# A change to a kernel

A Trainium2 kernel in Tile. Each change is traced through the code before it is run; then its result is given, and at the end why.

## The inputs

From the reference program:

~~~python
D_MODEL = 2048
BATCH = 1
SEQ = 256
DEPTH = 1
HEAD_DIM = 128
ROPE_THETA = 10000.0
Q_BLOCK = 128
NEG_INF = -1e30
FOX_HEADS = 6
NSA_HEADS = 4
CMP_LEN = 32
CMP_STRIDE = 16
CMP_HIDDEN = 256
SLC_LEN = 64
SLC_TOPN = 16
WIN = 512
SLC_FORCE = 1e4
DSA_HEADS = 6
DSA_KV_RANK = 256
IDX_HEADS = 16
IDX_DIM = 64
IDX_TOPK_MAX = 256
D_FF = ((8 * D_MODEL + 3 * 256 - 1) // (3 * 256)) * 256
PLE_DIM = 256
ALPHA = (2 * DEPTH) ** 0.25
BETA = (8 * DEPTH) ** -0.25
IN_COLS = sum(w for _, w in SPLITS)
kernel_name = 'hybrid_fox_nsa_dsa_deepnorm'
_drawn_inputs = setup_inputs
def setup_inputs(seed: int = 0) -> dict:
    key = jax.random.key(seed)
    ks = jax.random.split(key, 24)
    L, D = DEPTH, D_MODEL
    cw = CMP_LEN * HEAD_DIM
    def nrm(k, shape, s):
        return jax.random.normal(k, shape, jnp.float32) * s
    return {
        'x': nrm(ks[0], (BATCH, SEQ, D), 1.0),
        'p': nrm(ks[1], (DEPTH, BATCH, SEQ, PLE_DIM), 1.0),
        'w_in': nrm(ks[2], (L, D, IN_COLS), D ** -0.5),
        'fox_f_bias': 3.0 + nrm(ks[3], (L, FOX_HEADS), 0.5),
        'nsa_pe_k': nrm(ks[4], (L, CMP_LEN, HEAD_DIM), 0.1),
        'nsa_pe_v': nrm(ks[5], (L, CMP_LEN, HEAD_DIM), 0.1),
        'nsa_cmp_k1': nrm(ks[6], (L, cw, CMP_HIDDEN), cw ** -0.5),
        'nsa_cmp_k2': nrm(ks[7], (L, CMP_HIDDEN, HEAD_DIM), CMP_HIDDEN ** -0.5),
        'nsa_cmp_v1': nrm(ks[8], (L, cw, CMP_HIDDEN), cw ** -0.5),
        'nsa_cmp_v2': nrm(ks[9], (L, CMP_HIDDEN, HEAD_DIM), CMP_HIDDEN ** -0.5),
        'dsa_kv_norm': 1.0 + nrm(ks[10], (L, DSA_KV_RANK), 0.02),
        'dsa_kv_up': nrm(ks[11], (L, DSA_KV_RANK, 2 * HEAD_DIM), DSA_KV_RANK ** -0.5),
        'w_br_fox': nrm(ks[12], (L, FOX_HEADS * HEAD_DIM, D), (FOX_HEADS * HEAD_DIM) ** -0.5),
        'w_br_nsa': nrm(ks[13], (L, NSA_HEADS * HEAD_DIM, D), (NSA_HEADS * HEAD_DIM) ** -0.5),
        'w_br_dsa': nrm(ks[14], (L, DSA_HEADS * HEAD_DIM, D), (DSA_HEADS * HEAD_DIM) ** -0.5),
        'w_out': nrm(ks[15], (L, D, D), BETA * D ** -0.5),
        'ln1_g': 1.0 + nrm(ks[16], (L, D), 0.02),
        'ln1_b': nrm(ks[17], (L, D), 0.02),
        'w_ffn_in': nrm(ks[18], (L, D, 2 * D_FF), BETA * D ** -0.5),
        'w_ffn_out': nrm(ks[19], (L, D_FF, D), BETA * D_FF ** -0.5),
        'ln2_g': 1.0 + nrm(ks[20], (L, D), 0.02),
        'ln2_b': nrm(ks[21], (L, D), 0.02),
        'w_ple_in': nrm(ks[22], (L, PLE_DIM, D), BETA * PLE_DIM ** -0.5),
        'w_ple_gate': nrm(ks[23], (L, D, D), D ** -0.5),
    }
def setup_inputs(seed=0):
    import zlib
    import numpy as np
    out = dict(_drawn_inputs(seed))
    spreads = {}
    factors = {'nsa_pe_k': 8.0,
     'nsa_pe_v': 7.818,
     'nsa_cmp_k1': 3.347,
     'nsa_cmp_k2': 3.238,
     'dsa_kv_norm': 8.0,
     'ln1_g': 8.341,
     'ln1_b': 8.123,
     'ln2_g': 8.657,
     'ln2_b': 8.327,
     'fox_f_bias': 3.867}
    for name, (base, spread) in spreads.items():
        noise = np.random.default_rng([zlib.crc32(name.encode()), seed]).standard_normal(out[name].shape)
        drawn = base * np.exp(spread * noise) if base else spread * noise
        out[name] = jnp.asarray(drawn.astype(out[name].dtype))
    for name, factor in factors.items():
        out[name] = (out[name] * factor).astype(out[name].dtype)
    return out
~~~

## The kernel

This version passes the check below. Parts that the changes do not touch are left out, as marked.

~~~python
import math
from contextlib import ExitStack
import numpy as np
import concourse.bass as bass
import concourse.tile as tile
from concourse import mybir
from concourse._compat import with_exitstack
F32 = mybir.dt.float32
F32R = mybir.dt.float32r
AF = mybir.ActivationFunctionType
ALU = mybir.AluOpType
P = 128
S = 256
DM = 2048
KT = DM // P
DFF = 5632
HD = 128
SCALE = HD ** -0.5
ALPHA = 2.0 ** 0.25
NEG = -1e30
BIG = 3e38
NCMP = 15
PSUM = bass.MemoryType.PSUM
# ... lines 24 to 50 left out
def _const_array():
    parts, at = [], 0
    def add(name, a):
        nonlocal at
        full = np.zeros((P, a.shape[1]), np.float32)
        full[: a.shape[0]] = a
        CONST[name] = (at, a.shape[1])
        at += a.shape[1]
        parts.append(full)
    i = np.arange(P)
    causal = np.where(i[None, :] <= i[:, None], 0.0, NEG).astype(np.float32)
    add("ident", np.eye(P, dtype=np.float32))
    add("mask", np.concatenate([causal, np.zeros((P, P), np.float32), causal], 1))
    add("tri", (i[:, None] <= i[None, :]).astype(np.float32))
    def tables(dim):
        inv = np.float32(1.0) / (np.float32(10000.0) ** (np.arange(0, dim, 2, dtype=np.float32) / np.float32(dim)))
        ang = np.arange(S, dtype=np.float32)[:, None] * inv[None, :].astype(np.float32)
        return np.cos(ang).astype(np.float32), np.sin(ang).astype(np.float32)
    c, s = tables(HD)
    for h in range(2):
        add(f"cos{h}", np.concatenate([c[h * P:(h + 1) * P]] * 2, 1))
        add(f"sin{h}", s[h * P:(h + 1) * P])
    ends = np.arange(NCMP) * 16 + 31
    add("cosc", np.concatenate([c[ends]] * 2, 1))
    add("sinc", s[ends])
    c, s = tables(64)
    for h in range(2):
        add(f"icos{h}", np.concatenate([c[h * P:(h + 1) * P]] * 2, 1))
        add(f"isin{h}", s[h * P:(h + 1) * P])
    ok = (ends[None, :] <= np.arange(S)[:, None]).astype(np.float32)
    for h in range(2):
        add(f"cmask{h}", np.where(ok[h * P:(h + 1) * P] > 0, 0.0, NEG).astype(np.float32))
    for h in range(2):
        add(f"cok{h}", ok[h * P:(h + 1) * P])
    add("two", np.concatenate([np.eye(NCMP, dtype=np.float32)] * 2, 0))
    return np.concatenate(parts, 1)
_CONSTS = _const_array()
@with_exitstack
def build(ctx: ExitStack, tc: tile.TileContext, A: dict):
    nc = tc.nc
    PE, DVE, ACT, POOL = nc.tensor, nc.vector, nc.scalar, nc.gpsimd
    keep = ctx.enter_context(tc.tile_pool(name="keep", bufs=1))
    wp = ctx.enter_context(tc.tile_pool(name="wp", bufs=4))
# ... lines 94 to 106 stand in the diff
        ACT.activation(hi, src, AF.Copy)
        DVE.tensor_sub(lo, src, hi.bitcast(F32))
    def weight_group(src, nk, w):
        raw = wp.tile([P, 1024], F32, name="raw", bufs=3)
        hi = wp.tile([P, 1024], F32R, name="whi")
        lo = wp.tile([P, 1024], F32R, name="wlo")
        n = nk * w
        nc.sync.dma_start(raw[:, :n].rearrange("p (k w) -> p k w", k=nk), src)
# ... lines 115 to 143 stand in the diff
            self.t = []
            for pool in pools:
                self.add(pool)
        def add(self, pool):
            self.t.append(tuple(pool.tile([P, 4, S], F32R, name=f"k4{x}", tag="k4") for x in "hl"))
        def __call__(self, k):
            h, l = self.t[k // 4]
            return h[:, k % 4, :], l[:, k % 4, :]
        def put(self, k, n, half, src, hi_from=None):
            h, l = self.t[k // 4]
# ... lines 154 to 193 stand in the diff
            n = src.shape[0]
            h = d // 2
            tb = tm.tile([P, 512], F32, name="rb")
            s3 = src.rearrange("p (n d) -> p n d", n=nh)
            o3 = out.rearrange("p (n d) -> p n d", n=nh)
            b3 = tb[:n, :nh * d].rearrange("p (n d) -> p n d", n=nh)
            DVE.tensor_tensor(o3, s3, bc_heads(cos, nh), op=ALU.mult)
            DVE.tensor_tensor(b3[:, :, :h], s3[:, :, h:], bc_heads(sin, nh), op=ALU.mult)
            DVE.tensor_tensor(b3[:, :, h:], s3[:, :, :h], bc_heads(sin, nh), op=ALU.mult)
            DVE.tensor_sub(o3[:, :, :h], o3[:, :, :h], b3[:, :, :h])
# ... lines 204 to 214 stand in the diff
            p = tm.tile([P, 384], F32, name="p", bufs=3)
# ... lines 216 to 222 stand in the diff
            rr = sm.tile([P, 2], F32, name="rr")
            DVE.reciprocal(rr, rs)
            if gate is not None:
# ... lines 226 to 375 stand in the diff
                    b = blk[j][:, g * 4 + l, :]
# ... lines 377 to 387 stand in the diff
            DVE.tensor_copy(x, pg[:, :32].rearrange("p (n c) -> p n c", n=2)[:, :, :NCMP])
            DVE.tensor_mul(u, x, x)
            DVE.tensor_mul(u, u, x)
            DVE.scalar_tensor_tensor(u, u, 0.044715, x, op0=ALU.mult, op1=ALU.add)
# ... lines 392 to 489 stand in the diff
                if mix is not None:
                    DVE.tensor_add(g[:, h, :], g[:, h, :], mix[:, h, :])
            mix = g
        mixT.add(k4b)
        for h in range(2):
            to_dmajor(mixT, 4 * n, mix[:, h, :], h)
    Y = [[yp.tile([P, 512], F32, name="y") for _ in range(4)] for _ in range(2)]
    mhalf = keep.tile([P, 1], F32, name="mhalf")
    POOL.memset(mhalf, -0.5)
    def residual(n, ps, old, stats):
        for h in range(2):
            DVE.scalar_tensor_tensor(Y[h][n], old(h), ALPHA, ps[h], op0=ALU.mult, op1=ALU.add)
# ... lines 502 to 504 left out
    def params(g, b):
        out = []
        for n in range(4):
            t = g_tile()
            for i, a in enumerate((g, b)):
                nc.gpsimd.dma_start(t[:, i, :], A[a][n * 512:(n + 1) * 512].partition_broadcast(P))
            out.append(t)
        return out
    def layer_norm(stats, gb, T, pool):
        for _ in range(4):
            T.add(pool)
        for h in range(2):
            mv = st.tile([P, 2], F32, name="mv")
            rstd = st.tile([P, 1], F32, name="rstd")
            DVE.bn_aggr(mv, stats[h])
            DVE.tensor_scalar(rstd, mv[:, 1:2], 1e-5, None, op0=ALU.add)
# ... lines 521 to 536 stand in the diff
    hT = Halves()
# ... lines 538 to 544 stand in the diff
        ps = gemm(A["ffn_in"][11 + c], hT, KT, 512)
        actT.add(k4 if 3 <= c < 7 else k4b)
        for h in range(2):
            DVE.tensor_mul(a[:, h, :], a[:, h, :], ps[h])
# ... lines 549 to 555 stand in the diff
    pT = tuple(k4.tile([P, 2, S], F32R, name=f"pT{x}", tag="k4") for x in "hl")
    pr = g_tile()
    nc.sync.dma_start(pr[:, 0, :], A["pT"].rearrange("p k t -> p (k t)"))
# ... lines 559 to 565 stand in the diff
        E.append(e)
# ... lines 567 to 573 stand in the diff
            DVE.tensor_mul(s[:, h, :], s[:, h, :], E[n][:, h, :])
            DVE.tensor_add(s[:, h, :], s[:, h, :], Y[h][n])
            nc.sync.dma_start(A["out"][h, :, n * 512:(n + 1) * 512], s[:, h, :])
def _tiles(w, width):
    k, n = w.shape
    return np.ascontiguousarray(w.reshape(k // P, P, n // width, width).transpose(2, 1, 0, 3))
def _pack(i):
    i = {n: np.asarray(a) for n, a in i.items()}
    w_in = i["w_in"][0]
    d = {}
    for name, cols in CHUNKS.items():
        w = np.concatenate([w_in[:, a:b] for a, b in cols], 1)
        d["att_" + name] = _tiles(w, w.shape[1])[0]
    a, b = _cols("gate")
    d["gate"] = _tiles(w_in[:, a:b], 512)
    for n in ("fox", "nsa", "dsa"):
        d["br_" + n] = _tiles(i["w_br_" + n][0], 512)
    for n in ("out", "ffn_in", "ffn_out", "ple_in", "ple_gate"):
        d["w_out" if n == "out" else n] = _tiles(i["w_" + n][0], 512)
    x = i["x"][0]
    d["x"] = x.reshape(2, P, DM)
    d["xT"] = _tiles(np.ascontiguousarray(x.T), S)[0]
    d["pT"] = _tiles(np.ascontiguousarray(i["p"][0, 0].T), S)[0]
    d["peT"] = np.stack([i["nsa_pe_k"][0].T, i["nsa_pe_v"][0].T], 1)
    d["cmp1"] = np.stack([i[f"nsa_cmp_{n}1"][0].reshape(32, P, 256).transpose(1, 0, 2) for n in "kv"], 0)
    d["cmp2"] = np.stack([i[f"nsa_cmp_{n}2"][0].reshape(2, P, P).transpose(1, 0, 2) for n in "kv"], 1)
    d["kvup"] = i["dsa_kv_up"][0].reshape(2, P, 256).transpose(1, 0, 2)
    for n in ("dsa_kv_norm", "fox_f_bias", "ln1_g", "ln1_b", "ln2_g", "ln2_b"):
        d[n] = i[n][0]
    d["consts"] = _CONSTS
    return {n: np.ascontiguousarray(a) for n, a in d.items()}
def kernel(**inputs):
    import concourse.bacc as bacc
    from concourse.bass_utils import run_bass_kernel_spmd
    nc = bacc.Bacc("TRN2", target_bir_lowering=False, num_devices=1)
    arrays = _pack(inputs)
    A = {n: nc.dram_tensor(n, a.shape, mybir.dt.from_np(a.dtype), kind="ExternalInput").ap() for n, a in arrays.items()}
    A["out"] = nc.dram_tensor("out", (2, P, DM), F32, kind="ExternalOutput").ap()
# ... lines 612 to 615 left out
~~~

## The check

Each version is built for the chip and then run in the instruction-level simulator with its race detector on. The run must end, and the outputs must be finite and agree with the reference within bounds. A version can fail by a data race, a semaphore race, a deadlock, NaN or inf, wrong values, a read of memory that it has not written, or a refusal by the build. The simulator fills memory that was never written with NaN and refuses most reads of bytes that still belong to an earlier tile. Tile gives a tile its slot at its first write; tiles of one tag take their slots in the order in which the code first writes them, while other ready work may be reordered; a deadlock over slots is found when the kernel is built.

## Change 1, to the kernel above

~~~diff
--- before.py
+++ after.py
@@ -94,13 +94,10 @@
     k4 = ctx.enter_context(tc.tile_pool(name="k4", bufs=16))
     gp = ctx.enter_context(tc.tile_pool(name="gp", bufs=5))
     acc = ctx.enter_context(tc.tile_pool(name="acc", bufs=4, space=PSUM))
-    tpp = ctx.enter_context(tc.tile_pool(name="tpp", bufs=2, space=PSUM))
-    scp = ctx.enter_context(tc.tile_pool(name="scp", bufs=2, space=PSUM))
+    scp = ctx.enter_context(tc.tile_pool(name="scp", bufs=4, space=PSUM))
     ident = keep.tile([P, P], F32, name="ident")
     def acc_tile():
         return acc.tile([P, 512], F32, name="acc")
-    def tp_tile():
-        return tpp.tile([P, 512], F32, name="tp")
     def sc_tile():
         return scp.tile([P, 512], F32, name="sc")
     def halves(src, hi, lo):
@@ -115,29 +112,46 @@
         halves(raw[:, :n], hi[:, :n], lo[:, :n])
         v = lambda t: t[:, :n].rearrange("p (k w) -> p k w", k=nk)
         return v(hi), v(lo)
-    def gemm(src, X, kt, w, first=1, last=1):
+    side = []
+    def add(gen, *after):
+        task = {"gen": gen, "after": after, "done": False}
+        side.append(task)
+        return task
+    def tick(n=1, width=2):
+        for _ in range(n):
+            ready = [t for t in side if all(u["done"] for u in t["after"])][:width]
+            if not ready:
+                return False
+            t = ready[0]
+            side.remove(t)
+            try:
+                next(t["gen"])
+                side.insert(min(width - 1, len(side)), t)
+            except StopIteration:
+                t["done"] = True
+        return True
+    def gemm(src, X, kt, w, sizes=(), ticks=1):
         ps = [acc_tile() for _ in range(2)]
         nk = 1
         while nk * 2 * w <= 1024 and nk < 8:
             nk *= 2
-        groups = [(k, min(nk, kt - k)) for k in range(0, kt, nk)]
-        ng = len(groups)
-        sizes = [first] + [1] * (ng - first - last) + [last]
-        at = 0
-        for n in sizes:
+        rest, at = list(sizes), 0
+        while at < kt:
             W = []
-            for k0, nk in groups[at:at + n]:
-                W.append((k0, nk) + weight_group(src[:, k0:k0 + nk, :], nk, w))
-            at += n
+            for n in rest.pop(0) if rest else [nk]:
+                n = min(n, kt - at)
+                W.append((at, n) + weight_group(src[:, at:at + n, :], n, w))
+                at += n
             for half in range(2):
                 o = ps[half][:, :w]
                 c = slice(half * P, (half + 1) * P)
-                for k0, nk, hi, lo in W:
-                    for k in range(k0, k0 + nk):
+                for k0, n, hi, lo in W:
+                    for k in range(k0, k0 + n):
                         xh, xl = X(k)
                         PE.matmul(o, xh[:, c], hi[:, k - k0, :], start=(k == 0), stop=False)
                         PE.matmul(o, xl[:, c], hi[:, k - k0, :], start=False, stop=False)
                         PE.matmul(o, xh[:, c], lo[:, k - k0, :], start=False, stop=(k == kt - 1))
+            tick(ticks)
         return ps
     class Halves:
         def __init__(self, *pools):
@@ -154,40 +168,63 @@
             c = slice(half * P, (half + 1) * P)
             halves(src, h[:, k % 4:k % 4 + n, c], l[:, k % 4:k % 4 + n, c])
     def to_dmajor(X, k0, src, half):
-        tp = tp_tile()
+        tp = sc_tile()
         for i in range(4):
             PE.transpose(tp[:, i * P:(i + 1) * P], src[:, i * P:(i + 1) * P], ident)
         X.put(k0, 4, half, tp.rearrange("p (n t) -> p n t", n=4))
+    def g_tile():
+        return gp.tile([P, 2, 512], F32, name="g", tag="g")
+    def gates(n):
+        G = {}
+        for b, name in enumerate(("fox", "nsa", "dsa")):
+            ps = gemm(A["gate"][b * 4 + n], X, KT, 512)
+            G[name] = g_tile()
+            for h in range(2):
+                ACT.activation(G[name][:, h, :], ps[h], AF.Sigmoid)
+        return G
     with ExitStack() as at:
         ka = at.enter_context(tc.tile_pool(name="ka", bufs=8))
         cp = at.enter_context(tc.tile_pool(name="cp", bufs=1))
         tm = at.enter_context(tc.tile_pool(name="tm", bufs=2))
         sm = at.enter_context(tc.tile_pool(name="sm", bufs=4))
         X = Halves(*[k4] * 4)
-        for g in range(4):
-            raw = wp.tile([P, 1024], F32, name="raw", bufs=3)
-            nc.sync.dma_start(raw, A["xT"][:, g * 4:(g + 1) * 4, :].rearrange("p k t -> p (k t)"))
-            h, l = X.t[g]
-            halves(raw, h.rearrange("p k t -> p (k t)"), l.rearrange("p k t -> p (k t)"))
-        nconst = _CONSTS.shape[1]
-        cst = cp.tile([P, nconst], F32, name="cst")
-        nc.gpsimd.dma_start(cst, A["consts"])
+        x_at = [0]
+        def load_x(k):
+            while x_at[0] <= k:
+                k0 = x_at[0]
+                n = 2 if k0 < 4 else 4
+                raw = wp.tile([P, 4, S], F32, name="raw", bufs=3)
+                nc.sync.dma_start(raw[:, :n, :], A["xT"][:, k0:k0 + n, :])
+                h, l = X.t[k0 // 4]
+                b = slice(k0 % 4, k0 % 4 + n)
+                halves(raw[:, :n, :], h[:, b, :], l[:, b, :])
+                x_at[0] = k0 + n
+        def X_first(k):
+            load_x(k)
+            return X(k)
+        cst = cp.tile([P, _CONSTS.shape[1]], F32, name="cst")
         C = {n: cst[:, a:a + w] for n, (a, w) in CONST.items()}
-        POOL.tensor_copy(ident, C["ident"])
         gkv = cp.tile([P, 256], F32, name="gkv")
-        nc.gpsimd.dma_start(gkv, A["dsa_kv_norm"].partition_broadcast(P))
         fbias = cp.tile([P, 6], F32, name="fbias")
-        nc.gpsimd.dma_start(fbias, A["fox_f_bias"].partition_broadcast(P))
         peT = cp.tile([P, 2, 32], F32, name="peT")
-        nc.gpsimd.dma_start(peT, A["peT"])
         kvup = cp.tile([P, 2, 256], F32, name="kvup")
-        nc.gpsimd.dma_start(kvup, A["kvup"])
         cmp2 = cp.tile([P, 2, 2, P], F32, name="cmp2")
-        nc.gpsimd.dma_start(cmp2, A["cmp2"])
         half_c = cp.tile([P, 2], F32, name="half_c")
-        POOL.memset(half_c, -0.5)
         ones = cp.tile([P, P], F32, name="ones")
-        POOL.memset(ones, 1.0)
+        def load_constants():
+            yield
+            yield
+            yield
+            nc.sync.dma_start(cst, A["consts"])
+            POOL.tensor_copy(ident, C["ident"])
+            POOL.memset(half_c, -0.5)
+            POOL.memset(ones, 1.0)
+            yield
+            nc.sync.dma_start(gkv, A["dsa_kv_norm"].partition_broadcast(P))
+            nc.sync.dma_start(fbias, A["fox_f_bias"].partition_broadcast(P))
+            nc.sync.dma_start(peT, A["peT"])
+            nc.sync.dma_start(kvup, A["kvup"])
+            nc.sync.dma_start(cmp2, A["cmp2"])
         def bc_heads(t, nh):
             return t.unsqueeze(1).broadcast_to([t.shape[0], nh, t.shape[1]])
         def rope(src, nh, d, cos, sin, out):
@@ -204,11 +241,11 @@
             DVE.tensor_add(o3[:, :, h:], o3[:, :, h:], b3[:, :, h:])
         def transposed(src, dst, copy=None):
             n = src.shape[1] // P
-            tp = tp_tile()
+            tp = sc_tile()
             for i in range(n):
                 PE.transpose(tp[:, i * P:(i + 1) * P], src[:, i * P:(i + 1) * P], ident)
             (copy or ACT.copy)(dst, tp[:, :n * P].rearrange("p (n t) -> p n t", n=n))
-        def softmax(qT, kT, mask, neg_scale, gate=None):
+        def softmax(qT, kT, mask, gate, out):
             ps = sc_tile()
             PE.matmul(ps[:, 0:P], qT[:, 0:P], kT[:, 0:P], start=True, stop=True)
             PE.matmul(ps[:, P:384], qT[:, P:S], kT, start=True, stop=True)
@@ -216,7 +253,7 @@
             nm = sm.tile([P, 2], F32, name="nm")
             rs = sm.tile([P, 2], F32, name="rs")
             for h, c in enumerate((slice(0, P), slice(P, 384))):
-                DVE.tensor_tensor_reduce(p[:, c], ps[:, c], mask[:, c], scale=neg_scale, scalar=BIG,
+                DVE.tensor_tensor_reduce(p[:, c], ps[:, c], mask[:, c], scale=-SCALE, scalar=BIG,
                                          op0=ALU.add, op1=ALU.min, accum_out=nm[:, h:h + 1])
                 ACT.activation(p[:, c], p[:, c], AF.Exp, bias=nm[:, h:h + 1], scale=-1.0,
                                accum_out=rs[:, h:h + 1])
@@ -226,150 +263,169 @@
                 DVE.tensor_mul(rr, rr, gate)
             for h, c in enumerate((slice(0, P), slice(P, 384))):
                 DVE.tensor_scalar(p[:, c], p[:, c], rr[:, h:h + 1], None, op0=ALU.mult)
-            tp = tp_tile()
+            yield
+            tp = sc_tile()
             for i in range(3):
                 PE.transpose(tp[:, i * P:(i + 1) * P], p[:, i * P:(i + 1) * P], ident)
-            pT = tm.tile([P, 384], F32, name="pT")
-            ACT.copy(pT, tp[:, :384])
-            return pT
+            ACT.copy(out, tp[:, :384])
+        def probs():
+            return tm.tile([P, 384], F32, name="pT", bufs=3)
         def values(po, v, pT, start, stop):
             PE.matmul(po[:, 0:S], v(0), pT[:, 0:S], start=start, stop=False)
             PE.matmul(po[:, P:S], v(1), pT[:, S:384], start=False, stop=stop)
         def put_o(hl, po):
             halves(po[:, :S], *hl)
-        def chunk(name):
+        def chunk(name, **kw):
             w = sum(b - a for a, b in CHUNKS[name])
-            return gemm(A["att_" + name], X, KT, w)
-        ps = chunk("c1")
+            return gemm(A["att_" + name], kw.pop("x", X), KT, w, **kw)
+        hs = [slice(0, P), slice(P, S)]
         nsT = ka.tile([P, 4, S], F32, name="nsT", tag="ka")
         dkT = ka.tile([P, 4, S], F32, name="dkT", tag="ka")
-        nT = ka.tile([P, 4, S], F32, name="nT", tag="ka")
         vt = ka.tile([P, 2, 512], F32, name="vt", tag="ka")
         ssq = cp.tile([P, 2], F32, name="ssq")
-        junk = tm.tile([P, 512], F32, name="ra")
-        for h in range(2):
-            ACT.activation(junk[:, :256], ps[h][:, :256], AF.Square, accum_out=ssq[:, h:h + 1])
         rms = cp.tile([P, 2], F32, name="rms")
-        DVE.tensor_scalar(rms, ssq, 1.0 / 256.0, 1e-6, op0=ALU.mult, op1=ALU.add)
-        POOL.tensor_tensor(rms, rms, half_c, op=ALU.pow)
-        for h in range(2):
-            t = tm.tile([P, 512], F32, name="ra")
-            DVE.scalar_tensor_tensor(t[:, :256], ps[h][:, :256], rms[:, h:h + 1], gkv, op0=ALU.mult, op1=ALU.mult)
-            ACT.copy(t[:, 256:], ps[h][:, 256:])
-            tp = tp_tile()
-            for i in range(4):
-                PE.transpose(tp[:, i * P:(i + 1) * P], t[:, i * P:(i + 1) * P], ident)
-            tv = tp.rearrange("p (n t) -> p n t", n=4)
-            hs = slice(h * P, (h + 1) * P)
-            ACT.copy(nT[:, 0:2, hs], tv[:, 0:2, :])
-            DVE.tensor_copy(nsT[:, 2:4, hs], tv[:, 2:4, :])
-        for h in range(2):
-            hs = slice(h * P, (h + 1) * P)
-            pk = sc_tile()
-            for k in range(2):
-                PE.matmul(pk[:, :256], nT[:, k, hs], kvup[:, k, :], start=(k == 0), stop=(k == 1))
-            t = tm.tile([P, 512], F32, name="ra")
-            rope(pk[:, :P], 1, P, C[f"cos{h}"], C[f"sin{h}"], t[:, :P])
-            ACT.copy(vt[:, h, 256:384], pk[:, P:256])
-            transposed(t[:, :P], dkT[:, 2:3, hs])
-        blk = []
-        for j in range(2):
-            raw = nsT[:, 2 + j, :]
-            win = bass.AP(tensor=raw.tensor, offset=raw.offset, ap=[list(raw.ap[0]), [1, 32], [16, NCMP]])
-            a = tm.tile([P, 32, NCMP], F32, name="ra")
-            DVE.tensor_tensor(a, win, peT[:, j, :].unsqueeze(2).broadcast_to([P, 32, NCMP]), op=ALU.add)
-            b = ka.tile([P, 32, 2 * NCMP], F32R, name=f"blk{j}", tag="ka")
-            halves(a, b[:, :, :NCMP], b[:, :, NCMP:])
-            blk.append(b)
-        ps = chunk("sm")
         zs = cp.tile([P, 2, 98], F32, name="zs")
         g_nsa = cp.tile([P, 12, 2], F32, name="g_nsa")
         cum = cp.tile([P, 2, 6], F32, name="cum")
         lf = cp.tile([P, 4, 2, 6], F32, name="lf")
-        for h in range(2):
-            hs = slice(h * P, (h + 1) * P)
-            ACT.copy(zs[:, h, :], ps[h][:, :98])
-            t = tm.tile([P, 512], F32, name="ra")
-            rope(zs[:, h, :64], 1, 64, C[f"icos{h}"], C[f"isin{h}"], t[:, :64])
-            POOL.tensor_copy(t[:, 64:128], t[:, :64])
-            transposed(t[:, :P], dkT[:, 3:4, hs])
-            DVE.tensor_add(lf[:, 0, h, :], zs[:, h, 80:86], fbias)
-        DVE.tensor_scalar(zs[:, :, 64:80], zs[:, :, 64:80], 1.0 / 32.0, None, op0=ALU.mult)
-        ACT.activation(g_nsa, zs[:, :, 86:98].rearrange("p h g -> p g h"), AF.Sigmoid)
-        ACT.activation(lf[:, 1], lf[:, 0], AF.Abs)
-        ACT.activation(lf[:, 2], lf[:, 1], AF.Exp, scale=-1.0)
-        ACT.activation(lf[:, 2], lf[:, 2], AF.Ln, bias=1.0)
-        DVE.scalar_tensor_tensor(lf[:, 3], lf[:, 0], 0.0, lf[:, 2], op0=ALU.min, op1=ALU.subtract)
-        pc = sc_tile()
-        PE.matmul(pc[:, 0:6], C["tri"], lf[:, 3, 0, :], start=True, stop=True)
-        PE.matmul(pc[:, 6:12], ones, lf[:, 3, 0, :], start=True, stop=False)
-        PE.matmul(pc[:, 6:12], C["tri"], lf[:, 3, 1, :], start=False, stop=True)
-        DVE.tensor_scalar(cum, pc[:, :12].rearrange("p (h n) -> p h n", h=2), math.sqrt(HD), None, op0=ALU.mult)
-        iq = []
-        for name in ("c2", "c3"):
-            ps = chunk(name)
-            q = ka.tile([P, 4, S], F32, name="iq", tag="ka")
-            for h in range(2):
-                t = tm.tile([P, 512], F32, name="ra")
-                rope(ps[h], 8, 64, C[f"icos{h}"], C[f"isin{h}"], t)
-                transposed(t, q[:, :, h * P:(h + 1) * P])
-            iq.append(q)
         sel = cp.tile([P, 384], F32, name="sel")
         work = cp.tile([P, 384], F32, name="work")
-        POOL.tensor_copy(work, C["mask"])
-        for j in range(8):
-            q = iq[j // 4][:, j % 4, :]
-            for e in range(2):
-                r = slice(e * 64, (e + 1) * 64)
-                head = 2 * j + e
-                pi = sc_tile()
-                PE.matmul(pi[:, 0:P], q[r, 0:P], dkT[r, 3, 0:P], start=True, stop=True)
-                PE.matmul(pi[:, P:384], q[r, P:S], dkT[r, 3, :], start=True, stop=True)
-                t = tm.tile([P, 512], F32, name="ra")
-                ACT.activation(t[:, :384], pi[:, :384], AF.Relu)
-                for h, c in enumerate((slice(0, P), slice(P, 384))):
-                    DVE.scalar_tensor_tensor(work[:, c], t[:, c], zs[:, h, 64 + head:65 + head], work[:, c],
-                                             op0=ALU.mult, op1=ALU.add)
-        m8 = sm.tile([P, 8], F32, name="m8")
-        for c in (slice(0, P), slice(P, 384)):
-            for r in range(8):
-                DVE.max(m8, work[:, c])
-                DVE.match_replace(out=work[:, c], in_to_replace=m8, in_values=work[:, c], imm_value=-BIG)
-        DVE.tensor_scalar(sel, work, -2e38, NEG, op0=ALU.is_gt, op1=ALU.mult)
-        DVE.tensor_tensor(sel, sel, C["mask"], op=ALU.min)
-        O = Halves(*[k4] * 4)
-        O_nsa, O_fox, O_dsa = (lambda k: O(k)), (lambda k: O(4 + k)), (lambda k: O(10 + k))
-        vd = lambda b: vt[:, b, 256:384]
-        def dsa_head(n, qT):
-            pT = softmax(qT, dkT[:, 2, :], sel, -SCALE)
-            po = sc_tile()
-            values(po, vd, pT, True, True)
-            put_o(O_dsa(n), po)
-        ps = chunk("c4")
-        dq = ka.tile([P, 4, S], F32, name="dq", tag="ka")
-        for h in range(2):
-            t = tm.tile([P, 512], F32, name="ra")
-            rope(ps[h], 4, P, C[f"cos{h}"], C[f"sin{h}"], t)
-            transposed(t, dq[:, :, h * P:(h + 1) * P])
-        for n in range(4):
-            dsa_head(n, dq[:, n, :])
-        ps = chunk("c5")
-        for h in range(2):
-            hs = slice(h * P, (h + 1) * P)
-            t = tm.tile([P, 512], F32, name="ra")
-            rope(ps[h], 4, P, C[f"cos{h}"], C[f"sin{h}"], t)
-            tp = tp_tile()
-            for i in range(4):
-                PE.transpose(tp[:, i * P:(i + 1) * P], t[:, i * P:(i + 1) * P], ident)
-            tv = tp.rearrange("p (n t) -> p n t", n=4)
-            ACT.copy(dkT[:, 0:2, hs], tv[:, 0:2, :])
-            DVE.tensor_copy(nsT[:, 0:2, hs], tv[:, 2:4, :])
-        for n in range(2):
-            dsa_head(4 + n, dkT[:, n, :])
         cmpv = cp.tile([NCMP, P], F32, name="cmpv")
         cmpk = cp.tile([P, NCMP], F32, name="cmpk")
-        for j in range(2):
-            ph = acc_tile()
+        pc8 = cp.tile([P, 8, NCMP], F32, name="pc8")
+        mx = cp.tile([P, 3, 8], F32, name="mx")
+        O = Halves(*[k4] * 4)
+        blk = [None, None]
+        R = {}
+        def ra():
+            return tm.tile([P, 512], F32, name="ra", bufs=4)
+        def after_c1(ps):
+            junk = ra()
+            for h in range(2):
+                ACT.activation(junk[:, :256], ps[h][:, :256], AF.Square, accum_out=ssq[:, h:h + 1])
+            DVE.tensor_scalar(rms, ssq, 1.0 / 256.0, 1e-6, op0=ALU.mult, op1=ALU.add)
+            POOL.tensor_tensor(rms, rms, half_c, op=ALU.pow)
+            ts = []
+            for h in range(2):
+                t = ra()
+                DVE.scalar_tensor_tensor(t[:, :256], ps[h][:, :256], rms[:, h:h + 1], gkv, op0=ALU.mult, op1=ALU.mult)
+                ACT.copy(t[:, 256:], ps[h][:, 256:])
+                ts.append(t)
+            yield
+            nT = ka.tile([P, 4, S], F32, name="nT", tag="ka")
+            for h in range(2):
+                tp = sc_tile()
+                for i in range(4):
+                    PE.transpose(tp[:, i * P:(i + 1) * P], ts[h][:, i * P:(i + 1) * P], ident)
+                tv = tp.rearrange("p (n t) -> p n t", n=4)
+                ACT.copy(nT[:, 0:2, hs[h]], tv[:, 0:2, :])
+                DVE.tensor_copy(nsT[:, 2:4, hs[h]], tv[:, 2:4, :])
+                yield
+            for h in range(2):
+                pk = sc_tile()
+                for k in range(2):
+                    PE.matmul(pk[:, :256], nT[:, k, hs[h]], kvup[:, k, :], start=(k == 0), stop=(k == 1))
+                t = ra()
+                rope(pk[:, :P], 1, P, C[f"cos{h}"], C[f"sin{h}"], t[:, :P])
+                ACT.copy(vt[:, h, 256:384], pk[:, P:256])
+                yield
+                transposed(t[:, :P], dkT[:, 2:3, hs[h]])
+            for j in range(2):
+                raw = nsT[:, 2 + j, :]
+                win = bass.AP(tensor=raw.tensor, offset=raw.offset, ap=[list(raw.ap[0]), [1, 32], [16, NCMP]])
+                a = ra()[:, :32 * NCMP].rearrange("p (l c) -> p l c", l=32)
+                DVE.tensor_tensor(a, win, peT[:, j, :].unsqueeze(2).broadcast_to([P, 32, NCMP]), op=ALU.add)
+                b = ka.tile([P, 32, 2 * NCMP], F32R, name=f"blk{j}", tag="ka")
+                halves(a, b[:, :, :NCMP], b[:, :, NCMP:])
+                blk[j] = b
+                yield
+        def after_sm(ps):
+            ts = []
+            for h in range(2):
+                ACT.copy(zs[:, h, :], ps[h][:, :98])
+                t = ra()
+                rope(zs[:, h, :64], 1, 64, C[f"icos{h}"], C[f"isin{h}"], t[:, :64])
+                POOL.tensor_copy(t[:, 64:128], t[:, :64])
+                ts.append(t)
+                DVE.tensor_add(lf[:, 0, h, :], zs[:, h, 80:86], fbias)
+            DVE.tensor_scalar(zs[:, :, 64:80], zs[:, :, 64:80], 1.0 / 32.0, None, op0=ALU.mult)
+            ACT.activation(g_nsa, zs[:, :, 86:98].rearrange("p h g -> p g h"), AF.Sigmoid)
+            ACT.activation(lf[:, 1], lf[:, 0], AF.Abs)
+            ACT.activation(lf[:, 2], lf[:, 1], AF.Exp, scale=-1.0)
+            ACT.activation(lf[:, 2], lf[:, 2], AF.Ln, bias=1.0)
+            DVE.scalar_tensor_tensor(lf[:, 3], lf[:, 0], 0.0, lf[:, 2], op0=ALU.min, op1=ALU.subtract)
+            yield
+            for h in range(2):
+                transposed(ts[h][:, :P], dkT[:, 3:4, hs[h]])
+            yield
+            pc = sc_tile()
+            PE.matmul(pc[:, 0:6], C["tri"], lf[:, 3, 0, :], start=True, stop=True)
+            PE.matmul(pc[:, 6:12], ones, lf[:, 3, 0, :], start=True, stop=False)
+            PE.matmul(pc[:, 6:12], C["tri"], lf[:, 3, 1, :], start=False, stop=True)
+            DVE.tensor_scalar(cum, pc[:, :12].rearrange("p (h n) -> p h n", h=2), math.sqrt(HD), None, op0=ALU.mult)
+        def queries(ps, nh, d, dst):
+            w = nh * d
+            pre = "i" if d == 64 else ""
+            ts = []
+            for h in range(2):
+                t = ra()
+                rope(ps[h][:, :w], nh, d, C[f"{pre}cos{h}"], C[f"{pre}sin{h}"], t[:, :w])
+                ts.append(t)
+            yield
+            for h in range(2):
+                transposed(ts[h][:, :w], dst(h))
+                yield
+        def key_queries(ps):
+            ts = []
+            for h in range(2):
+                t = ra()
+                rope(ps[h], 4, P, C[f"cos{h}"], C[f"sin{h}"], t)
+                ts.append(t)
+            yield
+            for h in range(2):
+                tp = sc_tile()
+                for i in range(4):
+                    PE.transpose(tp[:, i * P:(i + 1) * P], ts[h][:, i * P:(i + 1) * P], ident)
+                tv = tp.rearrange("p (n t) -> p n t", n=4)
+                ACT.copy(dkT[:, 0:2, hs[h]], tv[:, 0:2, :])
+                DVE.tensor_copy(nsT[:, 0:2, hs[h]], tv[:, 2:4, :])
+                yield
+        def index_scores(i, q):
+            if i == 0:
+                POOL.tensor_copy(work, C["mask"])
+            for j in range(4):
+                ts = []
+                for e in range(2):
+                    r = slice(e * 64, (e + 1) * 64)
+                    pi = sc_tile()
+                    PE.matmul(pi[:, 0:P], q[r, j, 0:P], dkT[r, 3, 0:P], start=True, stop=True)
+                    PE.matmul(pi[:, P:384], q[r, j, P:S], dkT[r, 3, :], start=True, stop=True)
+                    t = ra()
+                    ACT.activation(t[:, :384], pi[:, :384], AF.Relu)
+                    head = 2 * (4 * i + j) + e
+                    for h, c in enumerate((slice(0, P), slice(P, 384))):
+                        DVE.scalar_tensor_tensor(work[:, c], t[:, c], zs[:, h, 64 + head:65 + head], work[:, c],
+                                                 op0=ALU.mult, op1=ALU.add)
+                yield
+        def choose():
+            m8 = sm.tile([P, 8], F32, name="m8")
+            for c in (slice(0, P), slice(P, 384)):
+                for r in range(8):
+                    DVE.max(m8, work[:, c])
+                    DVE.match_replace(out=work[:, c], in_to_replace=m8, in_values=work[:, c], imm_value=-BIG)
+                    if r % 4 == 3:
+                        yield
+            DVE.tensor_scalar(sel, work, -2e38, NEG, op0=ALU.is_gt, op1=ALU.mult)
+            DVE.tensor_tensor(sel, sel, C["mask"], op=ALU.min)
+        def dsa_head(n, qT):
+            pT = probs()
+            yield from softmax(qT, dkT[:, 2, :], sel, None, pT)
+            yield
+            po = sc_tile()
+            values(po, lambda b: vt[:, b, 256:384], pT, True, True)
+            put_o(O(10 + n), po)
+        def compress(j):
+            ph = sc_tile()
             for g in range(8):
                 hi, lo = weight_group(A["cmp1"][j, :, g * 4:(g + 1) * 4, :], 4, 256)
                 for l in range(4):
@@ -377,11 +433,13 @@
                     first, last = g == 0 and l == 0, g == 7 and l == 3
                     PE.matmul(ph[:2 * NCMP, :256], b, hi[:, l, :], start=first, stop=False)
                     PE.matmul(ph[:2 * NCMP, :256], b, lo[:, l, :], start=False, stop=last)
-            hs = tm.tile([2 * NCMP, 256], F32, name="ra")
-            ACT.copy(hs, ph[:2 * NCMP, :256])
+                yield
+            hid = tm.tile([2 * NCMP, 256], F32, name="hid", bufs=1)
+            ACT.copy(hid, ph[:2 * NCMP, :256])
+            yield
             pg = sc_tile()
             for n in range(2):
-                PE.matmul(pg[:, n * 16:n * 16 + NCMP], hs[:, n * P:(n + 1) * P], C["two"][:2 * NCMP, :],
+                PE.matmul(pg[:, n * 16:n * 16 + NCMP], hid[:, n * P:(n + 1) * P], C["two"][:2 * NCMP, :],
                           start=True, stop=True)
             x = sm.tile([P, 2, NCMP], F32, name="gx")
             u = sm.tile([P, 2, NCMP], F32, name="gu")
@@ -392,98 +450,132 @@
             ACT.activation(u, u, AF.Tanh, scale=math.sqrt(2.0 / math.pi))
             DVE.tensor_scalar(u, u, 1.0, 0.5, op0=ALU.add, op1=ALU.mult)
             DVE.tensor_mul(u, u, x)
+            yield
             pv = sc_tile()
             for n in range(2):
                 PE.matmul(pv[:NCMP, :P], u[:, n, :], cmp2[:, j, n, :], start=(n == 0), stop=(n == 1))
             if j == 1:
                 DVE.tensor_copy(cmpv, pv[:NCMP, :P])
-            else:
-                t = tm.tile([P, 512], F32, name="ra")
-                rope(pv[:NCMP, :P], 1, P, C["cosc"][:NCMP, :], C["sinc"][:NCMP, :], t[:NCMP, :P])
-                tp = tp_tile()
-                PE.transpose(tp[:, :NCMP], t[:NCMP, :P], ident[:NCMP, :NCMP])
-                DVE.tensor_copy(cmpk, tp[:, :NCMP])
-        ps6 = chunk("c6")
-        nq = ka.tile([P, 4, S], F32, name="nq", tag="ka")
-        for h in range(2):
-            t = tm.tile([P, 512], F32, name="ra")
-            rope(ps6[h][:, :384], 3, P, C[f"cos{h}"], C[f"sin{h}"], t[:, :384])
-            transposed(t[:, :384], nq[:, 0:3, h * P:(h + 1) * P])
-        ps7 = chunk("c7")
-        for h in range(2):
-            t = tm.tile([P, 512], F32, name="ra")
-            rope(ps7[h][:, :P], 1, P, C[f"cos{h}"], C[f"sin{h}"], t[:, :P])
-            transposed(t[:, :P], nq[:, 3:4, h * P:(h + 1) * P])
-            ACT.copy(vt[:, h, 0:256], ps7[h][:, P:384])
-        pcs = sc_tile()
-        pv8 = pcs[:, :128].rearrange("p (n c) -> p n c", c=16)
-        for n in range(4):
-            for h in range(2):
-                PE.matmul(pv8[:, 2 * n + h, :NCMP], nq[:, n, h * P:(h + 1) * P], cmpk, start=True, stop=True)
-        pc8 = cp.tile([P, 8, NCMP], F32, name="pc8")
-        mx = cp.tile([P, 3, 8], F32, name="mx")
-        for h in range(2):
-            DVE.tensor_tensor(pc8[:, h::2, :], pv8[:, h::2, :NCMP], bc_heads(C[f"cmask{h}"], 4), op=ALU.add)
-        DVE.tensor_reduce(mx[:, 0], pc8, axis=mybir.AxisListType.X, op=ALU.max)
-        DVE.tensor_tensor(pc8, pc8, mx[:, 0].unsqueeze(2).broadcast_to([P, 8, NCMP]), op=ALU.subtract)
-        ACT.activation(pc8, pc8, AF.Exp, scale=SCALE)
-        DVE.tensor_reduce(mx[:, 1], pc8, axis=mybir.AxisListType.X, op=ALU.add)
-        DVE.reciprocal(mx[:, 2], mx[:, 1])
-        DVE.tensor_tensor(mx[:, 2].rearrange("p (n h) -> p n h", h=2), mx[:, 2].rearrange("p (n h) -> p n h", h=2),
-                          g_nsa[:, 0::3, :], op=ALU.mult)
-        DVE.tensor_tensor(pc8, pc8, mx[:, 2].unsqueeze(2).broadcast_to([P, 8, NCMP]), op=ALU.mult)
-        for h in range(2):
-            DVE.tensor_tensor(pc8[:, h::2, :], pc8[:, h::2, :], bc_heads(C[f"cok{h}"], 4), op=ALU.mult)
-        for n in range(4):
-            pa = softmax(nq[:, n, :], nsT[:, 0, :], C["mask"], -SCALE, g_nsa[:, 3 * n + 1, :])
-            pb = softmax(nq[:, n, :], nsT[:, 1, :], C["mask"], -SCALE, g_nsa[:, 3 * n + 2, :])
-            tp = tp_tile()
-            for h in range(2):
-                PE.transpose(tp[:NCMP, h * P:(h + 1) * P], pc8[:, 2 * n + h, :], ident)
+                return
+            t = ra()
+            rope(pv[:NCMP, :P], 1, P, C["cosc"][:NCMP, :], C["sinc"][:NCMP, :], t[:NCMP, :P])
+            yield
+            tp = sc_tile()
+            PE.transpose(tp[:, :NCMP], t[:NCMP, :P], ident[:NCMP, :NCMP])
+            DVE.tensor_copy(cmpk, tp[:, :NCMP])
+        def compressed_probs(nq):
+            pv8 = sc_tile()[:, :128].rearrange("p (n c) -> p n c", c=16)
+            for n in range(4):
+                for h in range(2):
+                    PE.matmul(pv8[:, 2 * n + h, :NCMP], nq[:, n, hs[h]], cmpk, start=True, stop=True)
+            for h in range(2):
+                DVE.tensor_tensor(pc8[:, h::2, :], pv8[:, h::2, :NCMP], bc_heads(C[f"cmask{h}"], 4), op=ALU.add)
+            DVE.tensor_reduce(mx[:, 0], pc8, axis=mybir.AxisListType.X, op=ALU.max)
+            DVE.tensor_tensor(pc8, pc8, mx[:, 0].unsqueeze(2).broadcast_to([P, 8, NCMP]), op=ALU.subtract)
+            ACT.activation(pc8, pc8, AF.Exp, scale=SCALE)
+            DVE.tensor_reduce(mx[:, 1], pc8, axis=mybir.AxisListType.X, op=ALU.add)
+            DVE.reciprocal(mx[:, 2], mx[:, 1])
+            m2 = mx[:, 2].rearrange("p (n h) -> p n h", h=2)
+            DVE.tensor_tensor(m2, m2, g_nsa[:, 0::3, :], op=ALU.mult)
+            DVE.tensor_tensor(pc8, pc8, mx[:, 2].unsqueeze(2).broadcast_to([P, 8, NCMP]), op=ALU.mult)
+            for h in range(2):
+                DVE.tensor_tensor(pc8[:, h::2, :], pc8[:, h::2, :], bc_heads(C[f"cok{h}"], 4), op=ALU.mult)
+            yield
+        def nsa_head(n, nq):
+            pa, pb = probs(), probs()
+            yield from softmax(nq[:, n, :], nsT[:, 0, :], C["mask"], g_nsa[:, 3 * n + 1, :], pa)
+            yield
+            yield from softmax(nq[:, n, :], nsT[:, 1, :], C["mask"], g_nsa[:, 3 * n + 2, :], pb)
+            tp = sc_tile()
+            for h in range(2):
+                PE.transpose(tp[:NCMP, hs[h]], pc8[:, 2 * n + h, :], ident)
             pcT = tm.tile([NCMP, S], F32, name="pcT")
             DVE.tensor_copy(pcT, tp[:NCMP, :S])
+            yield
             po = sc_tile()
             values(po, lambda b: vt[:, b, 0:P], pa, True, False)
             values(po, lambda b: vt[:, b, P:256], pb, False, False)
             PE.matmul(po[:, :S], cmpv, pcT, start=False, stop=True)
-            put_o(O_nsa(n), po)
-        for n in range(6):
-            ps = chunk(f"f{n}")
-            t = tm.tile([P, 2, 256], F32, name="ra")
+            put_o(O(n), po)
+        def fox_head(n, ps):
+            t = tm.tile([P, 2, 256], F32, name="ra", bufs=4)
             fq = ka.tile([P, 4, S], F32, name="fq", tag="ka")
             fv = fq[:, 2, :].rearrange("p (h d) -> p h d", h=2)
             for h in range(2):
                 ACT.copy(t[:, h, :], ps[h][:, :256])
                 ACT.copy(fv[:, h, :], ps[h][:, 256:384])
-                transposed(t[:, h, :], fq[:, 0:2, h * P:(h + 1) * P])
-            tp = tp_tile()
-            for h in range(2):
-                PE.transpose(tp[:, h * P:(h + 1) * P], cum[:, h, n:n + 1].to_broadcast([P, P]), ident)
+            yield
+            for h in range(2):
+                transposed(t[:, h, :], fq[:, 0:2, hs[h]])
+            tp = sc_tile()
+            for h in range(2):
+                PE.transpose(tp[:, hs[h]], cum[:, h, n:n + 1].to_broadcast([P, P]), ident)
             bias = tm.tile([P, 384], F32, name="fb")
             DVE.scalar_tensor_tensor(bias[:, :P], tp[:, :P], cum[:, 0, n:n + 1], C["mask"][:, :P],
                                      op0=ALU.subtract, op1=ALU.add, reverse0=True)
             DVE.scalar_tensor_tensor(bias[:, P:], tp[:, :S], cum[:, 1, n:n + 1], C["mask"][:, P:],
                                      op0=ALU.subtract, op1=ALU.add, reverse0=True)
-            pT = softmax(fq[:, 0, :], fq[:, 1, :], bias, -SCALE)
+            yield
+            pT = probs()
+            yield from softmax(fq[:, 0, :], fq[:, 1, :], bias, None, pT)
+            yield
             po = sc_tile()
             values(po, lambda b: fv[:, b, :], pT, True, True)
-            put_o(O_fox(n), po)
+            put_o(O(4 + n), po)
+        def run(gen, *after):
+            next(gen)
+            return add(gen, *after)
+        T = {}
+        lc = add(load_constants())
+        ps = chunk("c1", x=X_first, sizes=[[1], [1]])
+        while not lc["done"]:
+            tick()
+        T["c1"] = run(after_c1(ps))
+        ps = chunk("sm")
+        T["sm"] = run(after_sm(ps))
+        iq = []
+        for i in range(2):
+            ps = chunk(f"c{2 + i}")
+            q = ka.tile([P, 4, S], F32, name="iq", tag="ka")
+            T[f"q{i}"] = run(queries(ps, 8, 64, lambda h, q=q: q[:, :, hs[h]]))
+            T[f"i{i}"] = add(index_scores(i, q), T[f"q{i}"], T["sm"])
+        T["choose"] = add(choose(), T["i0"], T["i1"])
+        T["k"] = add(compress(0), T["c1"])
+        ps = chunk("c4")
+        dq = ka.tile([P, 4, S], F32, name="dq", tag="ka")
+        T["dq"] = run(queries(ps, 4, P, lambda h: dq[:, :, hs[h]]))
+        for n in range(4):
+            add(dsa_head(n, dq[:, n, :]), T["dq"], T["choose"], T["c1"])
+        T["v"] = add(compress(1), T["k"])
+        ps = chunk("c5")
+        T["kq"] = run(key_queries(ps))
+        for n in range(2):
+            add(dsa_head(4 + n, dkT[:, n, :]), T["kq"], T["choose"])
+        ps = chunk("c6")
+        nq = ka.tile([P, 4, S], F32, name="nq", tag="ka")
+        T["nq"] = run(queries(ps, 3, P, lambda h: nq[:, 0:3, hs[h]]))
+        ps = chunk("c7")
+        for h in range(2):
+            ACT.copy(vt[:, h, 0:256], ps[h][:, P:384])
+        T["nq3"] = run(queries(ps, 1, P, lambda h: nq[:, 3:4, hs[h]]))
+        T["pc"] = add(compressed_probs(nq), T["nq"], T["nq3"], T["k"])
+        for n in range(4):
+            add(nsa_head(n, nq), T["pc"], T["kq"], T["v"])
+        for n in range(6):
+            ps = chunk(f"f{n}")
+            run(fox_head(n, ps))
+        G0 = gates(0)
+        while tick():
+            pass
     k4b = ctx.enter_context(tc.tile_pool(name="k4b", bufs=14))
     yp = ctx.enter_context(tc.tile_pool(name="yp", bufs=8))
     st = ctx.enter_context(tc.tile_pool(name="st", bufs=2))
-    def g_tile():
-        return gp.tile([P, 2, 512], F32, name="g", tag="g")
     mixT = Halves()
     for n in range(4):
-        G = {}
-        for b, name in enumerate(("fox", "nsa", "dsa")):
-            ps = gemm(A["gate"][b * 4 + n], X, KT, 512)
-            G[name] = g_tile()
-            for h in range(2):
-                ACT.activation(G[name][:, h, :], ps[h], AF.Sigmoid)
+        G = gates(n) if n else G0
         mix = None
-        for name, kt, Ob in (("dsa", 6, O_dsa), ("nsa", 4, O_nsa), ("fox", 6, O_fox)):
-            ps = gemm(A["br_" + name][n], Ob, kt, 512)
+        for name, kt, k0 in (("dsa", 6, 10), ("nsa", 4, 0), ("fox", 6, 4)):
+            ps = gemm(A["br_" + name][n], lambda k: O(k0 + k), kt, 512)
             g = G[name]
             for h in range(2):
                 DVE.tensor_mul(g[:, h, :], g[:, h, :], ps[h])
@@ -521,16 +613,15 @@
             POOL.tensor_tensor(rstd, rstd, mhalf, op=ALU.pow)
             for n in range(4):
                 y = Y[h][n]
-                DVE.tensor_scalar(y, y, mv[:, 0:1], rstd, op0=ALU.subtract, op1=ALU.mult)
-                DVE.tensor_mul(y, y, gb[n][:, 0, :])
-                DVE.tensor_add(y, y, gb[n][:, 1, :])
+                DVE.scalar_tensor_tensor(y, y, mv[:, 0:1], gb[n][:, 0, :], op0=ALU.subtract, op1=ALU.mult)
+                DVE.scalar_tensor_tensor(y, y, rstd, gb[n][:, 1, :], op0=ALU.mult, op1=ALU.add)
                 to_dmajor(T, 4 * n, y, h)
     stats = new_stats()
     gb = None
     for n in range(4):
         xt = g_tile()
         nc.gpsimd.dma_start(xt, A["x"][:, :, n * 512:(n + 1) * 512].rearrange("h p c -> p h c"))
-        ps = gemm(A["w_out"][n], mixT, KT, 512, last=3 if n == 3 else 1)
+        ps = gemm(A["w_out"][n], mixT, KT, 512, sizes=[[2]] * 5 + [[2, 2, 2]] if n == 3 else ())
         residual(n, ps, lambda h: xt[:, h, :], stats)
         if n == 1:
             gb = params("ln1_g", "ln1_b")
@@ -538,7 +629,7 @@
     layer_norm(stats, gb, hT, k4)
     actT = Halves()
     for c in range(11):
-        ps = gemm(A["ffn_in"][c], hT, KT, 512, first=3 if c == 0 else 1)
+        ps = gemm(A["ffn_in"][c], hT, KT, 512, sizes=[[2, 2, 2]] if c == 0 else ())
         a = g_tile()
         for h in range(2):
             ACT.activation(a[:, h, :], ps[h], AF.Silu)
@@ -549,7 +640,7 @@
             to_dmajor(actT, 4 * c, a[:, h, :], h)
     stats = new_stats()
     for n in range(4):
-        ps = gemm(A["ffn_out"][n], actT, 44, 512, last=3 if n == 3 else 1)
+        ps = gemm(A["ffn_out"][n], actT, 44, 512, sizes=[[2]] * 19 + [[2, 2, 2]] if n == 3 else ())
         residual(n, ps, lambda h: Y[h][n], stats)
         if n == 1:
             gb = params("ln2_g", "ln2_b")
@@ -559,7 +650,7 @@
     halves(pr[:, 0, :], pT[0].rearrange("p k t -> p (k t)"), pT[1].rearrange("p k t -> p (k t)"))
     E = []
     for n in range(4):
-        ps = gemm(A["ple_in"][n], lambda k: (pT[0][:, k, :], pT[1][:, k, :]), 2, 512, first=1, last=0)
+        ps = gemm(A["ple_in"][n], lambda k: (pT[0][:, k, :], pT[1][:, k, :]), 2, 512)
         e = k4b.tile([P, 2, 512], F32, name="ple", tag="k4")
         for h in range(2):
             ACT.copy(e[:, h, :], ps[h])
@@ -567,7 +658,7 @@
     h2T = Halves()
     layer_norm(stats, gb, h2T, k4)
     for n in range(4):
-        ps = gemm(A["ple_gate"][n], h2T, KT, 512, first=3 if n == 0 else 1, last=3 if n == 3 else 1)
+        ps = gemm(A["ple_gate"][n], h2T, KT, 512, sizes=([[2, 2, 2]] + [[2]] * 2 if n == 0 else [[2]] * 5 + [[2, 2, 2]]) if n in (0, 3) else ())
         s = g_tile()
         for h in range(2):
             ACT.activation(s[:, h, :], ps[h], AF.Sigmoid)
~~~

### Trace

**Step 1. Hunks in order.**
- Pools: `tpp` (2 banks) goes and `scp` grows to 4. All transposes and small products now share tag `sc`.
- `side`, `add`, `tick`; `gemm` takes `sizes` and calls `tick` after each weight batch.
- `to_dmajor` uses `sc_tile`; `g_tile` and `gates` move up.
- `load_x`, `load_constants`: x and constants arrive lazily, on the sync queue.
- `softmax` becomes a generator with `out`; `pT` gets 3 slots.
- Attention stages become generators. `ra` gets 4 slots, `hid` 1, `ka` stays at 8.
- The driver lists tasks with their `after` conditions; `G0` is computed inside.
- `layer_norm` is fused into two `scalar_tensor_tensor`; the later `gemm` calls pass `sizes`.

**Step 2. Space.** PSUM: `acc` 4 + `scp` 4 = 8 banks of 2 KiB, exactly the eight that the Trainium skill gives per partition.

SBUF in the attention phase, padded to 32 bytes:
- `keep` 544; `wp` 12288 + 16384 + 16384 = 45056; `k4` 65536; `gp` 20480; `ka` 32768.
- `cp`: `cst` has 1483 columns, 5952 bytes; the rest brings it to about 17344.
- `tm`: 8192 + 4096 + 4608 + 4608 + 1024 + 2048 + 3072 = 27648.
- `sm` about 1536.

The sum is 210912, below the skill's about 208 KiB. It fits.

**Step 3. Are x and the constants written before use?** `load_x(0)` writes k 0-1, `load_x(2)` k 2-3, then 4-7, 8-11, 12-15: every block of every `X.t`. `c1` is 512 wide by its uses (`:256`, `256:`). So batches are 1, 1, then seven of 2, which gives nine ticks. `load_constants` needs five `next` calls. All constants are written in code before `run(after_c1(ps))`.

**Step 4. Operand legality.** `tensor_scalar` became `scalar_tensor_tensor(y, y, mv[:, 0:1], gb..., subtract, mult)`, all SBUF on VectorE with [P,1] scalars. (y-mean)·g, then ·rstd + b, equals the old form. POOL compute instructions touch `ident`, `work`, `t`, `rms` and a few constant and statistics tiles, all SBUF. Nothing illegal is visible.

**Step 5. Can shared slots block a task, given the interleaving?** Run `tick` by hand. A stepped task returns to index 1 of `side`. For widths 384 and 512, `nk` = 2, so each chunk gives 8 ticks; `sm` (98) has `nk` = 8 and gives 2.

- `sm`: two ticks on `after_c1` (both nT transposes).
- `c2`: side [c1, sm]. They alternate; `sm` ends at tick 4, `c1` at tick 7, tick 8 is idle.
- `c3`: `q0` takes 3 ticks, `i0` takes 5 (four yields and the stop).
- `c4`: side [q1, i1, choose, k]. `q1` goes to index 1 behind the unready `i1` and stays `ready[0]`, ticks 1-3. Then `i1` takes ticks 4-8. `k`, which is `compress(0)`, has not begun.

**Step 6. Continue.** After `c4`, `run(queries(...))` writes two `ra` tiles (dq).
- `c5`: side [choose, k, dq, d0-d3, v]. Four steps each of `choose` and `k` (k1-k4).
- Then `T["kq"] = run(key_queries(ps))` writes two `ra` tiles, kq0 and kq1, read later by its transposes.
- `c6`: choose ends; k5, dq1, k6, dq2, k7, dq ends, k8. Side is [d0, k, d1, d2, d3, v, kq, d4, d5]. The dq `ra` tiles are released here.
- Then the `c6` `queries` writes nq0 and nq1. `kq` has not been stepped since its first `next`.

Four live `ra` tiles now exist: kq0, kq1, nq0, nq1. The tag has `bufs=4`.

**Step 7. What happens in `c7`?** Ticks: d0.1, k9 (`hid`), d0.2, k10 (gelu), d0.3 ends, k11, d1.1, k12.

k11 executes:
`t = ra()`
`rope(pv[:NCMP, :P], 1, P, ...)`
This is the fifth `ra` first write, so it must get a slot from kq0, kq1, nq0 or nq1. Each of those is released only after its `PE.transpose` reads, which the code emits after `c7` (`kq` sits behind d1, d2, d3; `nq` is behind it).

**Step 8. May those transposes be reordered ahead?** They are ready by data. But each first writes a fresh `sc` tile: `tp = sc_tile()` in `key_queries`, or `transposed` in `queries`. Tag `sc` is first written in code order, and k12 comes earlier:
`tp = sc_tile()`
`PE.transpose(tp[:, :NCMP], t[:NCMP, :P], ident[:NCMP, :NCMP])`
That transpose reads the `t` of k11.

The cycle: k11's rope waits for an `ra` slot; the slot waits for a kq or nq transpose; that transpose waits for its `sc` turn behind k12's `tp`; k12's `tp` waits for k11's rope. Four `sc` banks do not help, since the block is one of order, not of number.

**Step 9. Could the tick count be off?** CHUNKS is in left-out lines, but uses bound it: `c2`, `c4` and `c5` carry 512 columns, `c6` 3 heads = 384, `c7` 128 + 256 = 384; all give `nk` = 2 and 8 batches. An idle tick in `c2` absorbs any difference before it. The dq `ra` tiles are not among the four, and `choose` and `dsa_head` take no `ra`. The count stands.

**Step 10. Remaining places.** Two interleaved `nsa_head` tasks want four `pT` tiles out of three. The first head's `values` write `po` on a free `sc` bank and free `pa`, so that alone resolves by reordering. Fox tasks are appended with `fq` and `ra` already written, behind a long queue; `cum` is long finished by then, as `sm` ended in `c2`. This backlog puts more pressure on `ra`, but comes later than step 8. `dsa_head(4 + n)` does not list `T["c1"]`, yet c1 ended in `c2`, which closes it. The later `sizes` lists for `n == 3` cover kt: 5·2 + 6 = 16, and 19·2 + 6 = 44.

**Step 11. Weighing.** Space, operands and first reads hold. The slot cycle of step 8 depends only on code order, so it should appear on every schedule and be found while the slots are assigned at build. The forecast is a deadlock over `ra` and `sc`; the residual doubt is the unseen CHUNKS lines.

Verdict before the run: it deadlocks (chance of passing: 13 in 100).

### Result

The version deadlocked.

~~~text
DeadlockException: Deadlock detected!
Tile ra_1770 (needed by I-1772, InstTensorTensor from kernel.py::237) is waiting for a slot of tag 'ra' (without tag= or offset=, a tile's tag is its name) of pool 'tm' (bufs=4); all of that tag's slots are held by ra_1373, ra_1380, ra_1604, ra_1611.
Tile acc_2069 (needed by I-2077, InstMatmult from kernel.py::151) is waiting for a slot of tag 'acc' (without tag= or offset=, a tile's tag is its name) of pool 'acc' (bufs=4); all of that tag's slots are held by acc_1618, acc_1619, acc_1847, acc_1848.
Tile whi_2127 (needed by I-2130, InstActivation from kernel.py::104) is waiting for a slot of tag 'whi' (without tag= or offset=, a tile's tag is its name) of pool 'wp' (bufs=4); all of that tag's slots are held by whi_2050, whi_2072, whi_2095, whi_2113.
Tile raw_2183 (needed by I-2186, InstDMACopy from kernel.py::111) is waiting for a slot of tag 'raw' (without tag= or offset=, a tile's tag is its name) of pool 'wp' (bufs=3); all of that tag's slots are held by raw_2126, raw_2151, raw_2169.
If the tiles on a line above must be live at the same time, raise bufs= for their tag or give some of them another tag.
  line 703, in kernel: with tile.TileContext(nc) as tc:
~~~

## Trying a fix

Steps 6 to 8 found it: `ra_1770` is the k11 `rope` tile, and `ra_1373`, `ra_1380`, `ra_1604`, `ra_1611` are kq0, kq1, nq0, nq1. The staged tiles' transposes must precede other tasks' steps, which needs `run` to queue its task in front, not at the end.

~~~diff
--- before.py
+++ after.py
@@ -525,5 +525,7 @@
         def run(gen, *after):
             next(gen)
-            return add(gen, *after)
+            task = add(gen, *after)
+            side.insert(0, side.pop())
+            return task
         T = {}
         lc = add(load_constants())
~~~

A front task takes alternate ticks, so kq ends in `c6` at tick 5, nq in `c7`, nq3 in `f0`, and each `fox_head` within the next gemm; k11 in `f1` then finds free `ra` slots. Space is unchanged. Recounted, `ka` peaks at seven or eight tiles and `p` at three. Two interleaved `nsa_head` tasks still want four `pT` of three, which reordering should resolve. That and faults the deadlock hid are the remaining doubt. Chance of passing: 82 in 100.

The patched version passed the check.

The pass confirms that queueing staged tasks first cures the deadlock; the patched version was not run on a chip. The other tasks' earlier turns are given up. "must precede other tasks' steps" is too strong: in this cycle the kq or nq transposes had only to precede k12's `tp`, and another tag for `compress`'s `t` would break this cycle too, but would leave the backlog of step 10. The forecast's tick numbers rest on chunk widths inferred from uses.

## Why change 1 failed

The rule given with the check decides the case: tiles of one tag are first written in code order. A ready transpose therefore cannot take an `sc` tile ahead of one that the code writes earlier. Before the change, each stage finished with its `ra` tiles in code order before any later stage took one, so no staged tile stayed live across other work.

On a chip. The build stops while the instructions are being ordered, so no program exists and nothing reaches a chip.

The trace in hindsight. The forecast of a deadlock was right. Step 7 decided it and step 8 closed the cycle through `sc` order, which follows from the rule, as the message names no `sc` tile. Recounted: nine ticks in c1, eight each in c2 to c7, 1483 constant columns, 210912 bytes. Steps 3 and 9 inferred chunk widths from uses because CHUNKS is left out; the message's numbering fits them. The failing build stopped at slots, so its values were not tested. The patched version ran to the end with correct values. Its fox tasks go to the front, so it does not test the backlog of step 10. By the recount two `nsa_head` tasks still interleave there, and the three `pT` slots did not block them.

To carry over. When code is cut into interleaved generators that hold shared-tag tiles across a `yield`, list the tiles live at each tick. Where a tag has no free slot, check whether the release of every holder needs a tile, of any tag, whose turn in its tag comes after that of the waiting tile or of a tile that depends on it.
